# A change to a kernel

A Trainium2 kernel in Tile for eight cores. Each change is traced through the code before it is run; then its result is given, and at the end why.

## The inputs

From the reference program:

~~~python
D_MODEL = 2048
BATCH = 1
SEQ = 256
DEPTH = 2
MIX = D_MODEL
HALF = MIX // 2
HEAD_DIM = 128
N_HEADS = HALF // HEAD_DIM
POOL_WINDOWS = (2, 4, 8, 16)
POOL_GROUPS = len(POOL_WINDOWS)
POOL_GW = HALF // POOL_GROUPS
MOBA_BLOCK = 256
MOBA_TOPK = 3
MOBA_Q_CHUNK = 64
DSA_TOPK_MAX = 256
DSA_IDX_HEADS = 8
DSA_IDX_DIM = 64
DSA_Q_CHUNK = 128
CONV_WIDTH = 31
N_EVEN = (DEPTH + 1) // 2
N_ODD = DEPTH // 2
EVEN_WIDTHS = (HALF, HALF, HALF, HALF, MIX)
EVEN_IN = 4 * HALF + MIX
ODD_WIDTHS = (HALF, HALF, HALF, DSA_IDX_HEADS * DSA_IDX_DIM, DSA_IDX_HEADS, DSA_IDX_DIM, HALF, HALF, MIX)
ODD_IN = 5 * HALF + DSA_IDX_HEADS * DSA_IDX_DIM + DSA_IDX_HEADS + DSA_IDX_DIM + MIX
EPS = 1e-6
NEG_INF = -1e30
kernel_name = 'hybrid_pool_moba_dsa_conformer_trunk'
_drawn_inputs = setup_float32
def setup_float32(seed: int = 0) -> dict:
    key = jax.random.key(0)
    ks = jax.random.split(key, 18)
    f32 = jnp.float32
    def nrm(k, shape, s):
        return jax.random.normal(k, shape, f32) * s
    return {
        'x': nrm(ks[0], (BATCH, SEQ, D_MODEL), 1.0),
        'c': nrm(ks[1], (BATCH, D_MODEL), 1.0),
        'norm_g': 1.0 + nrm(ks[2], (DEPTH, D_MODEL), 0.02),
        'ada_w': nrm(ks[3], (DEPTH, D_MODEL, 3 * D_MODEL), 0.5 * D_MODEL ** -0.5),
        'ada_b': nrm(ks[4], (DEPTH, 3 * D_MODEL), 0.02),
        'w_out': nrm(ks[5], (DEPTH, MIX, D_MODEL), MIX ** -0.5),
        'ev_w_in': nrm(ks[6], (N_EVEN, D_MODEL, EVEN_IN), D_MODEL ** -0.5),
        'pool_w': nrm(ks[7], (N_EVEN, POOL_GROUPS, POOL_GW, POOL_GW), POOL_GW ** -0.5),
        'pool_scale': 1.0 + nrm(ks[8], (N_EVEN, HALF), 0.1),
        'moba_qn': 1.0 + nrm(ks[9], (N_EVEN, HEAD_DIM), 0.02),
        'moba_kn': 1.0 + nrm(ks[10], (N_EVEN, HEAD_DIM), 0.02),
        'od_w_in': nrm(ks[11], (N_ODD, D_MODEL, ODD_IN), D_MODEL ** -0.5),
        'dsa_qn': 1.0 + nrm(ks[12], (N_ODD, HEAD_DIM), 0.02),
        'dsa_kn': 1.0 + nrm(ks[13], (N_ODD, HEAD_DIM), 0.02),
        'conv_w': nrm(ks[14], (N_ODD, CONV_WIDTH, HALF), CONV_WIDTH ** -0.5),
        'conv_b': nrm(ks[15], (N_ODD, HALF), 0.02),
        'conv_ln_g': 1.0 + nrm(ks[16], (N_ODD, HALF), 0.02),
        'conv_ln_b': nrm(ks[17], (N_ODD, HALF), 0.02),
    }
def setup_float32(seed=0):
    import zlib
    import numpy as np
    out = dict(_drawn_inputs(seed))
    spreads = {}
    factors = {'norm_g': 5.089,
     'ada_b': 2.986,
     'pool_scale': 3.602,
     'moba_qn': 8.0,
     'moba_kn': 8.0,
     'dsa_qn': 8.0,
     'dsa_kn': 8.0,
     'conv_b': 8.0,
     'conv_ln_g': 8.0,
     'conv_ln_b': 8.0}
    for name, (base, spread) in spreads.items():
        noise = np.random.default_rng([zlib.crc32(name.encode()), seed]).standard_normal(out[name].shape)
        drawn = base * np.exp(spread * noise) if base else spread * noise
        out[name] = __import__('jax').numpy.asarray(drawn.astype(out[name].dtype))
    for name, factor in factors.items():
        out[name] = (out[name] * factor).astype(out[name].dtype)
    return out
def setup_inputs():
    return {k: jnp.asarray(v).astype(jnp.bfloat16) for k, v in setup_float32(0).items()}
~~~

## The kernel

This version passes the check below. Parts that the changes do not touch are left out, as marked.

~~~python
import contextlib
import math
import numpy as np
import concourse.bass as bass
from concourse import mybir
RG = [list(range(8))]
F32 = mybir.dt.float32
F32R = mybir.dt.float32r
F16 = mybir.dt.float16
BF16 = mybir.dt.bfloat16
AF = mybir.ActivationFunctionType
ALU = mybir.AluOpType
AX = mybir.AxisListType
C8 = ("core_a", "core_b", "hbm")
NEG = -1e30
YS = 1.0 / 16.0
XS = 1.0 / 16.0
def input_shard_spec():
    return {
        "norm_g": (None, C8),
        "w_out": (None, None, C8),
        "pool_w": (None, ("core_a", "core_b"), None, "hbm"),
        "pool_scale": (None, C8),
        "conv_w": (None, None, C8),
        "conv_b": (None, C8),
        "conv_ln_g": (None, C8),
        "conv_ln_b": (None, C8),
    }
def _tables():
    pos = np.arange(256)
    return np.where(pos[:, None] >= pos[None, :], 0.0, NEG).astype(np.float32).reshape(8, 32, 256)
def kernel(tc, ins, outs):
# ... lines 33 to 43 left out
    delt = np.tile(np.eye(32, dtype=np.float32), (4, 1))
    esel_d = nc.inline_tensor(esel.reshape(8, 256), name="tb_esel")
    delt_d = nc.inline_tensor(delt, name="tb_delt")
    sp, aq, gq = nc.sync, nc.scalar, nc.gpsimd
    PE, ACT, DVE, SPE = mybir.EngineType.PE, mybir.EngineType.Activation, mybir.EngineType.DVE, mybir.EngineType.SP
    pid = sp.partition_id()
    pida = aq.partition_id()
    pidv = nc.vector.partition_id()
    act = aq.activation
    V = nc.vector
    G = nc.gpsimd
    mm = nc.tensor.matmul
    SYNC = mybir.DependencyInfo(mybir.DependencyClass.Sync, mybir.DependencyReason.DATA)
    with (
        tc.tile_pool(name="sb", bufs=1) as sb,
        tc.tile_pool(name="wk", bufs=2) as wk,
        tc.tile_pool(name="ps", bufs=1, space=bass.MemoryType.PSUM) as ps,
        tc.manual_schedule(engines={PE, SPE, ACT, DVE}),
    ):
        def T(shape, dt, name, **k):
            return sb.tile(shape, dt, name=name, **k)
        def P(name, shape=(128, 512), dt=F32, tag="z", bufs=7):
            return ps.tile(list(shape), dt, name=name, tag=tag, bufs=bufs)
        wlog = []
        def wdma(dst, src, after=None, depth=3):
            i = sp.dma_start(out=dst, in_=src)
            if len(wlog) >= depth:
                tc.add_manual_dep(i.ins, wlog[-depth].ins.name, SYNC, reason="pace")
            if after is not None:
                tc.add_manual_dep(i.ins, after.ins.name, SYNC, reason="hold")
            wlog.append(i)
        ident = T([128, 128], F32, "ident")
        G.memset(ident[:], 1.0)
        G.affine_select(out=ident[:], in_=ident[:], pattern=[[-1, 128]], compare_op=ALU.is_equal, fill=0.0, base=0, channel_multiplier=1)
# ... lines 78 to 85 left out
        for t in range(2):
            G.dma_start(out=rows[20 + 6 * t : 26 + 6 * t, :], in_=abv[:, bass.ds(pidg * 256 + t * 128, 128)])
        G.dma_start(out=rows[16:20, :], in_=ins["norm_g"][:, :].rearrange("l (t p) -> (l t) p", p=128))
        x_n = [T([128, 2048], BF16, f"x_n{t}", tag=f"n{t}") for t in range(2)]
        for t in range(2):
            wdma(x_n[t][:], ins["x"][0, t * 128 : t * 128 + 128, :])
        nc.scalar.add_instruction(
            mybir.InstLoadActFuncSet(name=nc.get_next_instruction_name(), act_func_set_id=6, engine=ACT, ins=[], outs=[])
        )
        hcs = T([128, 2], F32, "hcs")
        aq.dma_start(out=hcs[:], in_=hc_d[bass.ds(pida, 1)].rearrange("o p c -> p (o c)"))
        rows2 = T([128, 128], BF16, "rows2")
        V.memset(rows2[:], 0.0)
        for i, nm in enumerate(("pool_scale", "moba_qn", "moba_kn", "dsa_qn", "dsa_kn", "conv_b", "conv_ln_g", "conv_ln_b")):
            G.dma_start(out=rows2[32 + i : 33 + i, :], in_=ins[nm][:, :])
        G.dma_start(out=rows2[40:71, :], in_=ins["conv_w"][0])
        ada = {}
        def ada_load(l, s, after=None, halves=(0, 1)):
            if halves[0] == 0:
                ada[l, s] = sb.tile([128, 16, 256], BF16, name=f"ada{l}{s}", tag="ada", bufs=3)
            src = ins["ada_w"][l].rearrange("(k p) n -> p k n", p=128)[:, :, bass.ds(pid * 256 + s * 2048, 256)]
            for h in halves:
                wdma(ada[l, s][:, h * 8 : h * 8 + 8, :], src[:, h * 8 : h * 8 + 8, :], after)
        ev = ins["ev_w_in"][0].rearrange("(k p) n -> p k n", p=128)
        od = ins["od_w_in"][0].rearrange("(k p) n -> p k n", p=128)
        wqk = T([128, 2, 16, 128], BF16, "wqk", tag="s8c")
        wu = T([128, 16, 256], BF16, "wu")
        wv = T([128, 16, 128], BF16, "wv", tag="s4b")
        wg = T([128, 2, 16, 128], BF16, "wg", tag="s8e")
        def ld(dst, src, off, n, after=None, halves=(0, 1)):
            for h in halves:
                wdma(dst[:, h * 8 : h * 8 + 8, :], src[:, h * 8 : h * 8 + 8, bass.ds(pid * n + off, n)], after)
        ada_load(0, 1)
        ld(wqk[:, 0], ev, 1024, 128, halves=(0,))
        ld(wqk[:, 1], ev, 2048, 128, halves=(0,))
        bias_s = T([128, 2, 256], BF16, "bias_s")
        band_s = T([128, 2, 256], F16, "band_s")
        pw = T([128, 2, 128], BF16, "pw")
        caus_s = T([32, 256], F32, "caus_s")
        esel_s = T([8, 256], F32, "esel_s")
        delt_s = T([128, 32], F32, "delt_s")
        eps = T([128, 1], F32, "eps")
        V.memset(eps[:], 1e-6)
        lnxs = T([128, 1], F32, "lnxs")
        V.memset(lnxs[:], -math.log(XS))
        lnxm = T([128, 1], F32, "lnxm")
        V.memset(lnxm[:], math.log(XS))
        lnys = T([128, 1], F32, "lnys")
        V.memset(lnys[:], math.log(YS))
        one_c = T([128, 1], F32, "one_c")
        V.memset(one_c[:], 1.0)
        wsrc = T([128, 512], BF16, "wsrc")
# ... lines 138 to 146 left out
        nwarm = [0]
        def warm(n):
            nwarm[0] += 1
            w = P(f"warm{nwarm[0]}")
            for _ in range(n):
                mm(w[:], ident_b[:], wsrc[:], start=True, stop=True)
        def sigmoid_of(dst, xc, lnf=None):
            act(dst, xc, AF.Exp, scale=-1.0)
            act(dst, dst, AF.Ln, bias=one_c[0 : dst.shape[0], :])
            if lnf is None:
                act(dst, dst, AF.Exp, scale=-1.0)
            else:
                act(dst, dst, AF.Exp, scale=-1.0, bias=lnf[:])
        class Exchange:
            open_block = None
            def __init__(self, outs):
                self.close()
                self.stack = contextlib.ExitStack()
                self.cc = self.stack.enter_context(tc.collective(replica_groups=RG, shared_outs=outs, sems=len(outs)))
                self.n = 0
                Exchange.open_block = self
            @staticmethod
            def close():
                if Exchange.open_block is not None:
                    Exchange.open_block.stack.close()
                    Exchange.open_block = None
            def send(self, dst, src, pattern="R p f -> S p R f", how="repeat"):
                sem = self.cc.sems[self.n]
                self.n += 1
                inc = self.cc.remote_dma_broadcast_einops(dst, src, remote_sem=sem, **{how: pattern})
                self.cc.wait_inc(sem, inc, acquire=[dst])
        warm(6)
        cp0 = P("cp0", (128, 16), BF16)
        nc.tensor.transpose(cp0[:], crow[:], ident_b[0:16, 0:16])
# ... lines 181 to 206 left out
        def copy_x(g, eng):
            eng(xT[:, 4 * g : 4 * g + 4, :], xps[g][:])
        mod = T([128, 2, 3, 2], F32, "mod")
        def ada_mm(l, s):
            pm = P(f"pm{l}{s}", (128, 2, 2), tag="pm", bufs=1)
            for t in range(2):
                for k in range(16):
                    mm(pm[:, t, :], ada[l, s][:, k, t * 128 : t * 128 + 128], cah[:, k, :], start=k == 0, stop=k == 15)
            return pm
        def ada_fin(l, s, pm):
            V.tensor_reduce(mod[:, l, s, :], pm[:], AX.X, ALU.add)
            o = 20 + l * 3 + s
            V.tensor_tensor(mod[:, l, s, :], mod[:, l, s, :], vec[:, o : o + 7 : 6], ALU.add)
        def ada_vec(l, s):
            ada_fin(l, s, ada_mm(l, s))
        def mk_a(dst, l):
            V.tensor_scalar(dst, mod[:, l, 1, :], XS, XS, ALU.mult, ALU.add)
            return V.tensor_tensor(dst, dst, vec[:, 16 + 2 * l : 18 + 2 * l], ALU.mult)
        def bcast_row(dst_ps, col2):
            for t in range(2):
                dg = wk.tile([128, 128], F32, name="dg", tag="dg")
                V.tensor_scalar(dg[:], ident[:], col2[:, t : t + 1], None, ALU.mult)
                mm(dst_ps[:, t * 128 : t * 128 + 128], ones[:], dg[:], start=True, stop=True)
        def stats(row_ps, col, l):
            lnv = wk.tile([128, 256], F32, name=f"lnv{l}", tag="lnv", bufs=1)
# ... lines 232 to 242 left out
        class Z:
            def __init__(self, nm, w, x, st):
                self.nm, self.w, self.x, self.st = nm, w, x, st
                self.z = P("z" + nm)
            def part(self, ks, first=True, x=None):
                for k in ks:
                    mm(self.z[:, 0:256], self.w[:, k, :], (x or self.x)(k)[:, 0:256], start=first and k == ks[0], stop=False)
                return self
            def whole(self, ks, first=True, last=True):
                for k in ks:
                    mm(self.z[:, 0:258], self.w[:, k, :], self.x(k)[:, 0:258], start=first and k == ks[0], stop=last and k == ks[-1])
                return self
            def shift(self):
                for k in range(16):
                    mm(self.z[:, 256:258], self.w[:, k, :], self.x(k)[:, 256:258], start=False, stop=k == 15)
                return self
            def bias(self):
                self.bp = wk.tile([128, 1], F32, name="bp" + self.nm, tag="bp")
                V.tensor_reduce(self.bp[:], self.z[:, 256:258], AX.X, ALU.add)
                return self
            def unscaled(self, dst):
                V.scalar_tensor_tensor(dst, self.st[0][:], self.bias().bp[:], self.z[:, 0:256], ALU.mult, ALU.add)
            def scaled(self):
                self.bias()
                t = wk.tile([128, 256], F32, name="zt" + self.nm, tag="zt")
                V.tensor_tensor(t[:], self.z[:, 0:256], self.st[1][:], ALU.mult)
                return t
        class QK:
            def __init__(self, src, nm, st):
                self.src, self.nm, self.sd2 = src, nm, st[3]
                self.sq = wk.tile([128, 256], F32R, name="sq" + nm, tag="sq")
                act(self.sq[:], src, AF.Square)
            def ssum(self):
                self.p = P("ssp" + self.nm)
                mm(self.p[:, 0:256], ones_r[:], self.sq[:], start=True, stop=False)
                mm(self.p[:, 0:256], ones_r[0:1, :], self.sd2[:], start=False, stop=True)
            def root(self):
                self.r = wk.tile([128, 256], F32, name="r" + self.nm, tag="qr")
                act(self.r[:], self.p[:, 0:256], AF.Ln, scale=1.0 / 128)
                act(self.r[:], self.r[:], AF.Exp, scale=-0.5)
            def fin(self, dst, col):
                self.root()
                V.scalar_tensor_tensor(dst, self.src, col, self.r[:], ALU.mult, ALU.mult)
        class Gate:
            def __init__(self, z, nm):
                t = z.scaled()
                self.c = T([128, 256], F32, "gc" + nm, tag="gc" + nm[1])
                self.s = T([128, 256], F32, "sg" + nm, tag="sg" + nm[1])
                V.tensor_scalar(self.c[:], t[:], z.bp[:], -40.0, ALU.add, ALU.max)
            def sig(self):
                sigmoid_of(self.s[:], self.c[:], lnys)
                return self
            def end(self):
                V.tensor_tensor(self.s[:], self.s[:], self.c[:], ALU.mult)
                return self.s[:]
        ada_vec(0, 1)
        mpay = T([128, 2], F32, "mpay")
        mp = mk_a(mpay[:], 0)
        mg = T([128, 8, 2], F32, "mg")
        bg = T([128, 8, 4], F16, "bg")
        ex = Exchange([mg[:], bg[:]])
        ex.send(mg[:], mpay[:])
        copy_x(0, V.tensor_copy)
        copy_x(1, nc.scalar.copy)
        copy_x(2, V.tensor_copy)
        copy_x(3, nc.scalar.copy)
        warm(10)
        sp.dma_start(out=caus_s[:], in_=caus_d[bass.ds(pid, 1)].rearrange("o q s -> q (o s)"))
        sp.dma_start(out=esel_s[:], in_=esel_d[:, :])
        sp.dma_start(out=delt_s[:], in_=delt_d[:, :])
        ld(wqk[:, 0], ev, 1024, 128, halves=(1,), after=mp)
        ld(wqk[:, 1], ev, 2048, 128, halves=(1,))
        ada_load(0, 0)
        ld(wg[:, 0], ev, 4096, 128)
        ld(wg[:, 1], ev, 5120, 128)
        for h in range(2):
            wdma(wu[:, h * 8 : h * 8 + 8, :], ev[:, h * 8 : h * 8 + 8, bass.ds((pid // 2) * 256, 256)])
        ld(wv, ev, 3072, 128)
        sp.dma_start(out=pw[:], in_=ins["pool_w"][0, 0].rearrange("(k p) n -> p k n", p=128))
        hh = T([128, 16, 258], F16, "hh", tag="s8b")
        hl = T([128, 16, 256], F16, "hl", tag="s8d")
        def mk_h(ks):
            for k in ks:
                A = mg[:, k // 2, k % 2 : k % 2 + 1]
                hi_k = act(hh[:, k, 0:256], xT[:, k, :], AF.Copy, scale=A)
                V.scalar_tensor_tensor(hl[:, k, :], xT[:, k, :], A, hh[:, k, 0:256], ALU.mult, ALU.subtract)
                if k == 0:
                    h0 = hi_k
            return h0
        xoT = T([128, 2, 256], F32, "xoT", tag="xoT")
        G.tensor_copy(xoT[:], xT[:, bass.ds(pidg * 2, 2), :])
        zqk = [Z("q0", wqk[:, 0], lambda k: hh[:, k, :], None), Z("k0", wqk[:, 1], lambda k: hh[:, k, :], None)]
        def qk_part(ks):
            for k in ks:
                for z in zqk:
                    mm(z.z[:, 0:256], z.w[:, k, :], hh[:, k, 0:256], start=k == 0, stop=False)
                    mm(z.z[:, 0:256], z.w[:, k, :], hl[:, k, :], start=False, stop=False)
        X0, X0l = lambda k: hh[:, k, :], lambda k: hl[:, k, :]
        h0 = mk_h(range(16))
        D = T([128, 2, 256], F32, "D", tag="sl")
        di = G.iota(D[:], [[-128, 2], [1, 256]], base=0, channel_multiplier=-1, allow_small_or_imprecise_dtypes=True)
        tc.add_manual_dep(di.ins, h0.ins.name, SYNC, reason="later")
        G.tensor_scalar(bias_s[:], D[:], hcs[:, 0:1], None, ALU.mult)
        G.affine_select(out=bias_s[:], in_=bias_s[:], pattern=[[128, 2], [-1, 256]], compare_op=ALU.is_ge, fill=NEG, base=0, channel_multiplier=1)
        rw = T([128, 256], F32, "rw", tag="tD")
        ri = G.iota(rw[:], [[1, 256]], base=1, channel_multiplier=0, allow_small_or_imprecise_dtypes=True)
        tc.add_manual_dep(ri.ins, h0.ins.name, SYNC, reason="later")
        G.tensor_scalar(rw[:], rw[:], hcs[:, 1:2], None, ALU.min)
# ... lines 351 to 358 left out
        V.tensor_tensor(bpay[:, :, 1], mod[:, 0, 0, :], bpay[:, :, 0], ALU.subtract)
        ex.send(bg[:], bpay[:].rearrange("p a b -> p (a b)"))
        qk_part(range(12, 16))
        st0 = stats(rp[:, 0:256], ssq[:], 0)
# ... lines 363 to 366 left out
        for t in range(2):
            di = G.tensor_scalar(D[:, t, :], D[:, t, :], hcs[:, 1:2], None, ALU.is_lt)
            tc.add_manual_dep(di.ins, b0.ins.name, SYNC, reason="later")
            G.tensor_tensor(D[:, t, :], D[:, t, :], rw[:], ALU.mult)
        G.affine_select(out=D[:], in_=D[:], pattern=[[-128, 2], [1, 256]], compare_op=ALU.is_ge, fill=0.0, base=0, channel_multiplier=-1)
# ... lines 372 to 374 left out
        yg0 = [T([128, 8, 256], F16, f"yg0{j}", tag=f"n{j}") for j in range(2)]
        ey0 = Exchange([yg0[0][:], yg0[1][:]])
        vp2 = P("vp2", (128, 128), BF16)
        nc.tensor.transpose(vp2[:], rows2[:], ident_b[:])
# ... lines 379 to 386 left out
        wo = [T([128, 16, 256], BF16, "wo0"), None]
        def wo_load(l, halves=(0, 1), after=None):
            if l:
                wo[1] = T([128, 16, 256], BF16, "wo1", tag="s8e")
            src = ins["w_out"][l].rearrange("(k p) n -> p k n", p=128)
            for h in halves:
                wdma(wo[l][:, h * 8 : h * 8 + 8, :], src[:, h * 8 : h * 8 + 8, :], after)
        ada_load(0, 2)
        ada_load(1, 1)
        wo_load(0)
        class Att:
            def __init__(self, nm, qT, kT):
                self.nm, self.qT, self.kT = nm, qT, kT
                self.pT = T([128, 2, 256], F16, "pT" + nm, tag="pT")
                self.s, self.p = [], []
            def scores(self, last=True):
                for t in range(2):
                    n = 128 * (t + 1)
                    s = P(f"s{self.nm}{t}")
                    mm(s[:, 0:n], self.qT[:, t * 128 : t * 128 + 128], self.kT[:, 0:n], start=True, stop=False)
                    mm(s[:, 0:n], ident_b[:], bias_s[:, t, 0:n], start=False, stop=last)
                    self.s.append(s)
            def mask(self, m):
                for t in range(2):
                    n = 128 * (t + 1)
                    mm(self.s[t][:, 0:n], idn[:], m[:, t, 0:n], start=False, stop=True)
            def softmax(self):
                self.st = []
                for t in range(2):
                    n = 128 * (t + 1)
                    s = self.s[t]
                    st = wk.tile([128, 4], F32, name=f"st{self.nm}{t}", tag="st")
                    V.tensor_reduce(st[:, 0:1], s[:, 0:n], AX.X, ALU.max, negate=True)
                    p = wk.tile([128, 256], F16, name=f"p{self.nm}{t}", tag="p")
                    act(p[:, 0:n], s[:, 0:n], AF.Exp, bias=st[:, 0:1], accum_out=st[:, 1:2])
                    self.p.append(p)
                    self.st.append(st)
            def norm(self):
                for t in range(2):
                    n = 128 * (t + 1)
                    st, p = self.st[t], self.p[t]
                    V.reciprocal(st[:, 2:3], st[:, 1:2])
                    V.tensor_scalar(p[:, 0:n], p[:, 0:n], st[:, 2:3], None, ALU.mult)
            def transp(self, cpy=V.tensor_copy):
                for t in range(2):
                    pp = P(f"pp{self.nm}{t}", (128, 2, 128), F16)
                    for u in range(t + 1):
                        nc.tensor.transpose(pp[:, u, :], self.p[t][:, u * 128 : u * 128 + 128], ident_h[:])
                    cpy(self.pT[:, 0 : t + 1, t * 128 : t * 128 + 128], pp[:, 0 : t + 1, :])
            def out(self, v):
                o = P("o" + self.nm)
                for t in range(2):
                    for u in range(t + 1):
                        mm(o[:, t * 128 : t * 128 + 128], v[:, u, :], self.pT[:, u, t * 128 : t * 128 + 128], start=u == 0, stop=u == t)
                return o
# ... lines 442 to 449 left out
        def mk_diag(js):
            for j in js:
                V.tensor_scalar(diag[:, j, :], ident_b[:], vec2[:, 40 + j : 41 + j], None, ALU.mult)
# ... lines 453 to 455 left out
        zg01.whole(range(16))
        for i, d in enumerate((qT0, kT0)):
            nqk[i].ssum()
            nqk[i].fin(d[:], qs[:, i : i + 1])
        us = T([128, 2, 2, 256], F16, "us")
        def u_rows(t):
            zu = P(f"zu{t}")
            for k in range(16):
                mm(zu[:, 0:256], hh[:, k, t * 128 : t * 128 + 128], wu[:, k, :], start=k == 0, stop=k == 15)
            return zu
        def u_out(t, zu):
            act(us[:, 0, t, :], zu[:, 0:256], AF.Copy, scale=st0[2][:, t : t + 1])
            V.scalar_tensor_tensor(us[:, 1, t, :], zu[:, 0:256], st0[2][:, t : t + 1], us[:, 0, t, :], ALU.mult, ALU.subtract)
# ... lines 469 to 485 left out
        for t in range(2):
            if t == 1:
                dT = T([128, 2, 2, 256], F16, "dT", tag="dT")
                dp = P("dp")
                for c in range(2):
                    for i in range(2):
                        for u in range(2):
                            mm(dp[:, c * 256 : c * 256 + 256], us[:, i, u, c * 128 : c * 128 + 128], band_s[:, u, :], start=i + u == 0, stop=i + u == 2)
                nc.scalar.copy(dT[:, 0].rearrange("p a b -> p (a b)"), dp[:])
                V.tensor_tensor(dT[:, 1].rearrange("p a b -> p (a b)"), dp[:], dT[:, 0].rearrange("p a b -> p (a b)"), ALU.subtract)
            for k in range(16):
# ... lines 497 to 503 left out
        y00 = V.scalar_tensor_tensor(ypay0[0][:], yp[:, 0:256], vec2[:, 32:33], sg00, ALU.mult, ALU.mult)
        ey0.send(yg0[0][:], ypay0[0][:])
        bvp = P("bvp0")
        for k in range(16):
            mm(bvp[:, 0:2], wv[:, k, :], hh[:, k, 256:258], start=k == 0, stop=k == 15)
        bv0 = T([128, 1], F32, "bv0")
        V.tensor_reduce(bv0[:], bvp[:, 0:2], AX.X, ALU.add)
        o0 = a0.out(vs)
        y01 = V.scalar_tensor_tensor(ypay0[1][:], o0[:, 0:256], bv0[:], sg01, ALU.add, ALU.mult)
        ey0.send(yg0[1][:], ypay0[1][:])
        warm(2)
        ada_vec(0, 2)
        gate0 = T([128, 2], F32, "gate0")
        V.tensor_scalar(gate0[:], mod[:, 0, 2, :], 1.0 / YS, None, ALU.mult)
        warm(2)
        ada_vec(1, 1)
        A1 = T([128, 2], F32, "A1")
        mk_a(A1[:], 1)
        warm(1)
        mk_diag(range(16, 31))
        xos = [P("xo0"), P("xo1")]
        for f in range(2):
            for r in range(8):
                mm(xos[f][:, 0:256], wo[0][:, r, f * 128 : f * 128 + 128], yg0[0][:, r, :], start=r == 0, stop=False)
        wix = T([128, 2, 648], BF16, "wix")
        wz = T([128, 5, 16, 128], BF16, "wz", tag="s20")
        wzg = T([128, 2, 16, 128], BF16, "wzg", tag="s8d")
        wdma(wix[:, :, 0:584], od[:, bass.ds(pid * 2, 2), 3072:3656], after=y01)
        sp.dma_start(out=wix[:, :, 584:648], in_=od[:, bass.ds(pid * 2, 2), 3592:3656])
        ada_load(1, 0)
        x1 = T([128, 2, 256], F32, "x1")
        sq1 = T([128, 2, 256], F32R, "sq1", tag="sl")
        xhi = [T([128, 256], F16, f"xhi{f}") for f in range(2)]
        xlo = T([128, 2, 256], F16, "xlo")
        blo = T([128, 2, 2], F16, "blo")
        xgh2 = T([128, 2, 8, 258], F16, "xgh", tag="h01")
        xgh = [xgh2[:, f] for f in range(2)]
        bg1 = T([128, 8, 4], F16, "bg1")
        sqg = T([8, 256], F32, "sqg")
        qpr = T([128, 8, 192], F32, "qpr", tag="h23")
        bsg = T([128, 8, 6], F32, "bsg")
        kig = T([128, 8, 32], F32, "kig")
        mkg = T([32, 8, 256], BF16, "mkg", tag="s4")
        clg = T([8, 512], F32, "clg")
        ex1 = Exchange([xgh[0][:, :, 0:256], xgh[1][:, :, 0:256], sqg[:], qpr[:], bg1[:], bsg[:], kig[:], clg[:], mkg[:]])
        CT = [(0, 128), (128, 128), (256, 128), (384, 128), (520, 128), (512, 128)]
        pay = T([128, 8, 192], F32, "pay", tag="s8b")
        G.memset(pay[:, :, 160:192], 0.0)
        bsum = T([128, 6], F32, "bsum")
        G.memset(bsum[:], 0.0)
        zix = []
        def idx(f, lo):
            src = xlo[:, f, :] if lo else xhi[f][:]
            for j, (c, m) in enumerate(CT):
                mm(zix[j // 2][0:m, j % 2 * 256 : j % 2 * 256 + 256], wix[:, f, c : c + m], src, start=f + lo + j % 2 == 0, stop=f + lo == 2 and j % 2 == 1)
        for f in range(2):
            for r in range(8):
                mm(xos[f][:, 0:256], wo[0][:, 8 + r, f * 128 : f * 128 + 128], yg0[1][:, r, :], start=False, stop=r == 7)
            V.scalar_tensor_tensor(x1[:, f, :], xos[f][:, 0:256], gate0[:, f : f + 1], xoT[:, f, :], ALU.mult, ALU.add)
            xi = act(xhi[f][:], x1[:, f, :], AF.Copy, scale=A1[:, f : f + 1])
            ex1.send(xgh[f][:, :, 0:256], xhi[f][:])
            act(sq1[:, f, :], x1[:, f, :], AF.Square)
        zix += [P(f"zix{i}") for i in range(3)]
        sqp = P("sqp")
        for f in range(2):
            V.scalar_tensor_tensor(xlo[:, f, :], x1[:, f, :], A1[:, f : f + 1], xhi[f][:], ALU.mult, ALU.subtract)
        idx(0, 0)
        idx(0, 1)
        for f in range(2):
            mm(sqp[0:1, 0:256], ones_r[:, 0:1], sq1[:, f, :], start=f == 0, stop=f == 1)
        idx(1, 0)
        idx(1, 1)
        sqr = T([1, 256], F32, "sqr")
        sqi = nc.scalar.copy(sqr[:], sqp[0:1, 0:256])
        ex1.send(sqg[:], sqr[:], "R p f -> S (R p) f")
        nc.scalar.copy(pay[:, :, 0:64].rearrange("p s (j q) -> p j s q", j=2), zix[0][:].rearrange("p (j s q) -> p j s q", j=2, s=8))
        V.tensor_copy(pay[:, :, 64:128].rearrange("p s (j q) -> p j s q", j=2), zix[1][:].rearrange("p (j s q) -> p j s q", j=2, s=8))
        nc.scalar.copy(pay[:, :, 128:160], zix[2][:, 0:256].rearrange("p (s q) -> p s q", s=8))
        V.tensor_copy(pay[0:8, :, 160:192], zix[2][0:8, 256:512].rearrange("p (s q) -> p s q", s=8))
        ex1.send(qpr[:], pay[:], "R p S f -> S p R f", "rearrange")
        ada_vec(1, 0)
        V.tensor_copy(blo[:, :, 0], mod[:, 1, 0, :])
        xl = V.tensor_tensor(blo[:, :, 1], mod[:, 1, 0, :], blo[:, :, 0], ALU.subtract)
        ex1.send(bg1[:], blo[:].rearrange("p a b -> p (a b)"))
        x1n = T([128, 2, 256], F32, "x1n", tag="xoT")
        xnp = P("xnp", (128, 2, 256))
        for t in range(2):
            for f in range(2):
                nc.tensor.transpose(xnp[:, t, f * 128 : f * 128 + 128], x1[:, f, t * 128 : t * 128 + 128], ident[:])
        nc.scalar.copy(x1n[:], xnp[:])
        warm(4)
        bix = P("bix")
        for j, (c, m) in enumerate(CT):
            for f in range(2):
                mm(bix[0:m, 2 * j : 2 * j + 2], wix[:, f, c : c + m], blo[:, f, :], start=j + f == 0, stop=j + f == 6)
        V.tensor_reduce(bsum[:, 0:5], bix[:, 0:10].rearrange("p (j b) -> p j b", b=2), AX.X, ALU.add)
        bsi = V.tensor_reduce(bsum[0:8, 5:6], bix[0:8, 10:12], AX.X, ALU.add)
        ex1.send(bsg[:], bsum[:])
        Q = T([128, 8, 32], F32, "Q")
        G.memset(Q[:], 0.0)
        ZO = {"q": 0, "k": 1024, "v": 2048, "ga": 3656, "gb": 4680, "g0": 5704, "g1": 6728}
        ZI = {"gb": 0, "ga": 1, "q": 2, "k": 3, "v": 4, "g0": 5, "g1": 6}
        def ldz(nm, **k):
            ld(wz[:, ZI[nm]] if ZI[nm] < 5 else wzg[:, ZI[nm] - 5], od, ZO[nm], 128, **k)
        ldz("gb", halves=(0,))
        ldz("gb", after=sqi, halves=(1,))
        ldz("ga", after=bsi)
        for f in range(2):
            V.tensor_copy(xgh[f][:, :, 256:258], bg1[:, :, 2 * f : 2 * f + 2])
        rcp = P("rcp")
        for t in range(2):
            mm(rcp[:, t : t + 1], sqg[:, t * 128 : t * 128 + 128], ones[0:8, 0:1], start=True, stop=True)
        stp = P("stp")
        mm(stp[:, 0:256], ones[0:8, :], sqg[:], start=True, stop=True)
        st1 = stats(stp[:, 0:256], rcp[:, 0:2], 1)
        sd1, rs1, rsc = st1[0], st1[1], st1[2]
        sdo = T([128, 32], F32, "sdo")
        nc.scalar.copy(sdo[:], sd1[:, bass.ds(pida * 32, 32)])
        rso = T([128, 32], F32, "rso")
        nc.scalar.copy(rso[:], rs1[:, bass.ds(pida * 32, 32)])
        KS = [range(8), range(8, 16)]
        def Z1(nm):
            w = wz[:, ZI[nm]] if ZI[nm] < 5 else wzg[:, ZI[nm] - 5]
            z = Z("1" + nm, w, lambda k: xgh[k % 2][:, k // 2, :], st1)
            z.half = lambda f: z.whole(KS[f], first=f == 0, last=f == 1)
            return z
        class Lift:
            def __init__(self, z):
                self.st = z.st
                self.t = wk.tile([128, 258], F32, name="lz" + z.nm, tag="lz")
                nc.scalar.copy(self.t[:], z.z[:, 0:258])
                self.b = wk.tile([128, 1], F32, name="lb" + z.nm, tag="lb")
                G.tensor_tensor(self.b[:], self.t[:, 256:257], self.t[:, 257:258], ALU.add)
            def unscaled(self, dst):
                G.tensor_scalar(dst, self.st[0][:], self.b[:], None, ALU.mult)
                G.tensor_tensor(dst, dst, self.t[:, 0:256], ALU.add)
            def scaled(self):
                G.tensor_tensor(self.t[:, 0:256], self.t[:, 0:256], self.st[1][:], ALU.mult)
                G.tensor_scalar(self.t[:, 0:256], self.t[:, 0:256], self.b[:], None, ALU.add)
                return self.t[:, 0:256]
        wsel = T([128, 2, 32], F32, "wsel")
        zgb, zga = Z1("gb"), Z1("ga")
        zgb.part(KS[0]).part(KS[1], first=False)
        for k in range(16):
            mm(zgb.z[:, 256:258], zgb.w[:, k, :], bg1[:, k // 2, k % 2 * 2 : k % 2 * 2 + 2], start=False, stop=k == 15)
        qsum = T([128, 198], F32, "qsum")
        V.tensor_reduce(qsum[:, 192:198], bsg[:].rearrange("p r f -> p f r"), AX.X, ALU.add)
        V.tensor_reduce(qsum[:, 128:160], qpr[:, :, 128:160].rearrange("p r f -> p f r"), AX.X, ALU.add)
        kio = T([128, 32], F32, "kio")
        V.scalar_tensor_tensor(kio[:], sdo[:], qsum[:, 196:197], qsum[:, 128:160], ALU.mult, ALU.add)
        kii = V.tensor_tensor(kio[:], kio[:], rso[:], ALU.mult)
        ex1.send(kig[:], kio[:])
        gbc = T([128, 256], F32, "gbc", tag="tC")
        V.tensor_scalar(gbc[:], zgb.scaled()[:], zgb.bp[:], -40.0, ALU.add, ALU.max)
        eg = T([128, 256], F32, "eg", tag="tD")
        sigmoid_of(eg[:], gbc[:])
        V.tensor_reduce(qsum[:, 160:192], qpr[:, :, 160:192].rearrange("p r f -> p f r"), AX.X, ALU.add)
        qsi = V.tensor_reduce(qsum[:, 0:128], qpr[:, :, 0:128].rearrange("p r f -> p f r"), AX.X, ALU.add)
        for nm in ("q", "k", "v", "g1"):
            ldz(nm, after=kii)
        ldz("g0")
        qb = T([128, 4, 32], F32, "qb")
        V.tensor_tensor(qb[:], sdo[:].unsqueeze(1).to_broadcast([128, 4, 32]), qsum[:, 192:196].unsqueeze(2).to_broadcast([128, 4, 32]), ALU.mult)
        for h in range(2):
            hs = slice(64 * h, 64 * h + 64)
            V.tensor_tensor(Q[hs, h : h + 7 : 2, :], qb[hs], qsum[hs, 0:128].rearrange("p (a b) -> p a b", a=4), ALU.add)
        wi_own = T([8, 32], F32, "wi_own")
        V.scalar_tensor_tensor(wi_own[:], sdo[0:8, :], qsum[0:8, 197:198], qsum[0:8, 160:192], ALU.mult, ALU.add)
        warm(2)
        zga.half(0).half(1)
        V.tensor_tensor(eg[:], eg[:], rs1[:], ALU.mult)
        up = T([128, 286], F16, "up")
        V.memset(up[:, 0:30], 0.0)
        zga.bias()
        V.scalar_tensor_tensor(gbc[:], sd1[:], zga.bp[:], zga.z[:, 0:256], ALU.mult, ALU.add)
        V.tensor_tensor(up[:, 30:286], gbc[:], eg[:], ALU.mult)
        lg = T([128, 2, 256], F32, "lg", tag="sl")
        for a in range(2):
            lp = P(f"lp{a}")
            mm(lp[:, 0:256], Q[:, a * 4 : a * 4 + 4, :].rearrange("p a b -> p (a b)"), kig[:].rearrange("p a b -> p (a b)"), start=True, stop=True)
            act(lg[:, a, :], lp[:, 0:256], AF.Relu)
        wp2 = P("wp2")
        for a in range(2):
            mm(wp2[:, a * 32 : a * 32 + 32], esel_s[:, a * 128 : a * 128 + 128], wi_own[:], start=True, stop=True)
        zq1 = Z1("q").half(0)
        for a in range(2):
            V.tensor_tensor(wsel[:, a, :], wp2[:, a * 32 : a * 32 + 32], delt_s[:], ALU.mult)
        scp = P("scp")
        for a in range(2):
            mm(scp[0:32, 0:256], wsel[:, a, :], lg[:, a, :], start=a == 0, stop=a == 1)
        score = T([32, 256], F32, "score")
        V.tensor_tensor(score[:], scp[0:32, 0:256], caus_s[:], ALU.add)
        work = T([32, 256], F32, "work")
        for i in range(8):
            src = work if i else score
            m8 = wk.tile([32, 8], F32, name=f"m8{i}", tag="m8")
            V.max(m8[:], src[:])
            V.match_replace(work[:], m8[:], src[:], -3.0e38)
        mskb = T([32, 256], BF16, "mskb")
        mki = V.tensor_tensor(mskb[:], work[:], score[:], ALU.is_equal)
# ... lines 704 to 724 left out
        clp = P("clp")
        mm(clp[0:1, :], ones_r[:, 0:1], cv[:], start=True, stop=True)
        zk1.half(1)
        clr = T([1, 512], F32, "clr")
        cli = nc.scalar.copy(clr[:], clp[0:1, :])
        act(cvf[:], cp[:, 0:256], AF.Identity, bias=vec2[:, 37:38])
        ex1.send(clg[:], clr[:], "R p f -> S (R p) f")
        ex1.send(mkg[:], mskb[:])
        ada_load(1, 2, after=mki, halves=(0,))
        msk = T([128, 2, 256], BF16, "msk", tag="dT")
        for rr in range(4):
            sp.dma_start(out=msk[32 * rr : 32 * rr + 32, :, :], in_=mkg[:, rr : rr + 5 : 4, :])
        ada_load(1, 2, halves=(1,))
        wo_load(1)
        yg1 = [T([128, 8, 256], F16, f"yg1{j}", tag=f"n{j}") for j in range(2)]
        ey1 = Exchange([yg1[1][:], yg1[0][:]])
        zk1.unscaled(kz[:])
        nk = QK(kz[:], "k1", st1)
# ... lines 743 to 745 left out
        def v_rows(t):
            for f in range(2):
                for r in range(8):
                    mm(zv1[:, t * 128 : t * 128 + 128], xgh[f][:, r, t * 128 : t * 128 + 128], wv1[:, 2 * r + f, :], start=(f, r) == (0, 0), stop=(f, r) == (1, 7))
        v_rows(0)
        ctp = P("ctp")
        mm(ctp[:], ones[0:8, :], clg[:], start=True, stop=True)
        nk.ssum()
        nk.fin(kT1[:], qs[:, 3:4])
        v_rows(1)
        warm(2)
        mu = T([128, 256], F32, "mu")
        act(mu[:], ctp[:, 0:256], AF.Copy, scale=1.0 / 1024)
# ... lines 759 to 774 left out
        V.scalar_tensor_tensor(yn[:], yn[:], vec2[:, 38:39], va[:], ALU.mult, ALU.mult)
        V.tensor_scalar(yn[:], yn[:], vec2[:, 39:40], -40.0, ALU.add, ALU.max)
        yc = T([128, 256], F32, "yc")
        act(yc[:], yn[:], AF.Exp, scale=-1.0)
# ... lines 779 to 783 left out
        a1.norm()
        V.tensor_tensor(yc[:], g11.s[:], yc[:], ALU.add)
        act(yc[:], yc[:], AF.Exp, scale=-1.0, bias=lnys[:])
        ypay1 = [T([128, 256], F16, f"ypay1{j}") for j in range(2)]
        zg0 = Z1("g0").half(0).half(1)
        a1.transp(nc.scalar.copy)
        bvp = P("bvp")
        for f in range(2):
            for r in range(8):
                mm(bvp[:, 0:2], wv1[:, 2 * r + f, :], xgh[f][:, r, 256:258], start=(f, r) == (0, 0), stop=(f, r) == (1, 7))
        bv = T([128, 1], F32, "bv")
        g10 = Gate(zg0, "10").sig()
        V.tensor_tensor(ypay1[1][:], yn[:], yc[:], ALU.mult)
        ey1.send(yg1[1][:], ypay1[1][:])
        V.tensor_reduce(bv[:], bvp[:, 0:2], AX.X, ALU.add)
        pm12 = ada_mm(1, 2)
        o1 = a1.out(vn)
        warm(5)
        oc = T([128, 256], F32, "oc", tag="tC")
        V.scalar_tensor_tensor(oc[:], o1[:, 0:256], bv[:], g10.c[:], ALU.add, ALU.mult)
        ada_fin(1, 2, pm12)
        gate1 = T([128, 2], F32, "gate1")
        V.tensor_scalar(gate1[:], mod[:, 1, 2, :], 1.0 / YS, None, ALU.mult)
        gp = P("gp")
        bcast_row(gp[:, 0:256], gate1)
        gb1 = T([128, 256], F32, "gb1")
        V.tensor_tensor(ypay1[0][:], oc[:], g10.s[:], ALU.mult)
        ey1.send(yg1[0][:], ypay1[0][:])
        nc.scalar.copy(gb1[:], gp[:, 0:256])
        warm(2)
        og2 = T([128, 2, 8, 256], BF16, "og", tag="h01")
        og = [og2[:, t] for t in range(2)]
        eo = Exchange([og[0], og[1]])
        xf = [P("xf0"), P("xf1")]
        for t in range(2):
            for r in range(8):
                mm(xf[t][:, 0:256], yg1[1][:, r, t * 128 : t * 128 + 128], wo[1][:, 8 + r, :], start=r == 0, stop=False)
        ov = outs[0][0].rearrange("(t p) (r n) -> p t r n", p=128, n=256)
        for t in range(2):
            for r in range(8):
                mm(xf[t][:, 0:256], yg1[0][:, r, t * 128 : t * 128 + 128], wo[1][:, r, :], start=False, stop=r == 7)
            tt = wk.tile([128, 256], F32, name="tt", tag="zt")
            V.tensor_tensor(tt[:], xf[t][:, 0:256], gb1[:], ALU.mult)
            opay = T([128, 256], BF16, f"opay{t}")
            V.tensor_tensor(opay[:], tt[:], x1n[:, t, :], ALU.add)
            eo.send(og[t], opay[:])
        Exchange.close()
        for t in range(2):
            sp.dma_start(out=ov[:, t], in_=og[t])
~~~

## The check

Each version is built for the chip and then run in the instruction-level simulator with its race detector on. The run must end, and the outputs must be finite and agree with the reference within bounds. A version can fail by a data race, a semaphore race, a deadlock, NaN or inf, wrong values, a read of memory that it has not written, or a refusal by the build. The simulator fills memory that was never written with NaN and refuses most reads of bytes that still belong to an earlier tile. Tile gives a tile its slot at its first write; tiles of one tag take their slots in the order in which the code first writes them, while other ready work may be reordered; a deadlock over slots is found when the kernel is built.

## Change 1, to the kernel above

~~~diff
--- before.py
+++ after.py
@@ -122,7 +122,7 @@
         band_s = T([128, 2, 256], F16, "band_s")
         pw = T([128, 2, 128], BF16, "pw")
         caus_s = T([32, 256], F32, "caus_s")
-        esel_s = T([8, 256], F32, "esel_s")
+        esel_s = T([128, 256], F32, "esel_s")
         delt_s = T([128, 32], F32, "delt_s")
         eps = T([128, 1], F32, "eps")
         V.memset(eps[:], 1e-6)
@@ -308,7 +308,7 @@
         copy_x(3, nc.scalar.copy)
         warm(10)
         sp.dma_start(out=caus_s[:], in_=caus_d[bass.ds(pid, 1)].rearrange("o q s -> q (o s)"))
-        sp.dma_start(out=esel_s[:], in_=esel_d[:, :])
+        sp.dma_start(out=esel_s[64:72, :], in_=esel_d[:, :])
         sp.dma_start(out=delt_s[:], in_=delt_d[:, :])
         ld(wqk[:, 0], ev, 1024, 128, halves=(1,), after=mp)
         ld(wqk[:, 1], ev, 2048, 128, halves=(1,))
@@ -525,11 +525,12 @@
         for f in range(2):
             for r in range(8):
                 mm(xos[f][:, 0:256], wo[0][:, r, f * 128 : f * 128 + 128], yg0[0][:, r, :], start=r == 0, stop=False)
-        wix = T([128, 2, 648], BF16, "wix")
+        wix = T([128, 2, 584], BF16, "wix")
         wz = T([128, 5, 16, 128], BF16, "wz", tag="s20")
         wzg = T([128, 2, 16, 128], BF16, "wzg", tag="s8d")
-        wdma(wix[:, :, 0:584], od[:, bass.ds(pid * 2, 2), 3072:3656], after=y01)
-        sp.dma_start(out=wix[:, :, 584:648], in_=od[:, bass.ds(pid * 2, 2), 3592:3656])
+        wdma(wix[:, :, 0:512], od[:, bass.ds(pid * 2, 2), 3072:3584], after=y01)
+        sp.dma_start(out=wix[:, :, 512:576], in_=od[:, bass.ds(pid * 2, 2), 3592:3656])
+        sp.dma_start(out=wix[:, :, 576:584], in_=od[:, bass.ds(pid * 2, 2), 3584:3592])
         ada_load(1, 0)
         x1 = T([128, 2, 256], F32, "x1")
         sq1 = T([128, 2, 256], F32R, "sq1", tag="sl")
@@ -540,22 +541,22 @@
         xgh = [xgh2[:, f] for f in range(2)]
         bg1 = T([128, 8, 4], F16, "bg1")
         sqg = T([8, 256], F32, "sqg")
-        qpr = T([128, 8, 192], F32, "qpr", tag="h23")
-        bsg = T([128, 8, 6], F32, "bsg")
+        qpr = T([128, 8, 160], F32, "qpr", tag="h23")
+        bsg = T([128, 8, 5], F32, "bsg")
         kig = T([128, 8, 32], F32, "kig")
         mkg = T([32, 8, 256], BF16, "mkg", tag="s4")
         clg = T([8, 512], F32, "clg")
-        ex1 = Exchange([xgh[0][:, :, 0:256], xgh[1][:, :, 0:256], sqg[:], qpr[:], bg1[:], bsg[:], kig[:], clg[:], mkg[:]])
-        CT = [(0, 128), (128, 128), (256, 128), (384, 128), (520, 128), (512, 128)]
-        pay = T([128, 8, 192], F32, "pay", tag="s8b")
-        G.memset(pay[:, :, 160:192], 0.0)
-        bsum = T([128, 6], F32, "bsum")
+        ex1 = Exchange([xgh[0][:, :, 0:256], xgh[1][:, :, 0:256], sqg[:], qpr[:], bg1[:], bsg[:], kig[0:64], kig[64:128], clg[:], mkg[:]])
+        CT = [(0, 128), (128, 128), (256, 128), (384, 128), (512, 72)]
+        pay = T([128, 8, 160], F32, "pay", tag="s8b")
+        G.memset(pay[64:128, :, 128:160], 0.0)
+        bsum = T([128, 5], F32, "bsum")
         G.memset(bsum[:], 0.0)
         zix = []
         def idx(f, lo):
             src = xlo[:, f, :] if lo else xhi[f][:]
             for j, (c, m) in enumerate(CT):
-                mm(zix[j // 2][0:m, j % 2 * 256 : j % 2 * 256 + 256], wix[:, f, c : c + m], src, start=f + lo + j % 2 == 0, stop=f + lo == 2 and j % 2 == 1)
+                mm(zix[j // 2][0:m, j % 2 * 256 : j % 2 * 256 + 256], wix[:, f, c : c + m], src, start=f + lo + j % 2 == 0, stop=f + lo == 2 and (j % 2 == 1 or j == 4))
         for f in range(2):
             for r in range(8):
                 mm(xos[f][:, 0:256], wo[0][:, 8 + r, f * 128 : f * 128 + 128], yg0[1][:, r, :], start=False, stop=r == 7)
@@ -578,8 +579,7 @@
         ex1.send(sqg[:], sqr[:], "R p f -> S (R p) f")
         nc.scalar.copy(pay[:, :, 0:64].rearrange("p s (j q) -> p j s q", j=2), zix[0][:].rearrange("p (j s q) -> p j s q", j=2, s=8))
         V.tensor_copy(pay[:, :, 64:128].rearrange("p s (j q) -> p j s q", j=2), zix[1][:].rearrange("p (j s q) -> p j s q", j=2, s=8))
-        nc.scalar.copy(pay[:, :, 128:160], zix[2][:, 0:256].rearrange("p (s q) -> p s q", s=8))
-        V.tensor_copy(pay[0:8, :, 160:192], zix[2][0:8, 256:512].rearrange("p (s q) -> p s q", s=8))
+        nc.scalar.copy(pay[0:72, :, 128:160], zix[2][0:72, 0:256].rearrange("p (s q) -> p s q", s=8))
         ex1.send(qpr[:], pay[:], "R p S f -> S p R f", "rearrange")
         ada_vec(1, 0)
         V.tensor_copy(blo[:, :, 0], mod[:, 1, 0, :])
@@ -593,11 +593,11 @@
         nc.scalar.copy(x1n[:], xnp[:])
         warm(4)
         bix = P("bix")
-        for j, (c, m) in enumerate(CT):
+        for j, (c, m) in sorted(enumerate(CT), key=lambda e: (e[0] + 1) % 5):
             for f in range(2):
-                mm(bix[0:m, 2 * j : 2 * j + 2], wix[:, f, c : c + m], blo[:, f, :], start=j + f == 0, stop=j + f == 6)
-        V.tensor_reduce(bsum[:, 0:5], bix[:, 0:10].rearrange("p (j b) -> p j b", b=2), AX.X, ALU.add)
-        bsi = V.tensor_reduce(bsum[0:8, 5:6], bix[0:8, 10:12], AX.X, ALU.add)
+                mm(bix[0:m, 2 * j : 2 * j + 2], wix[:, f, c : c + m], blo[:, f, :], start=j == 4 and f == 0, stop=j == 3 and f == 1)
+        V.tensor_reduce(bsum[:, 0:4], bix[:, 0:8].rearrange("p (j b) -> p j b", b=2), AX.X, ALU.add)
+        bsi = V.tensor_reduce(bsum[0:72, 4:5], bix[0:72, 8:10], AX.X, ALU.add)
         ex1.send(bsg[:], bsum[:])
         Q = T([128, 8, 32], F32, "Q")
         G.memset(Q[:], 0.0)
@@ -646,29 +646,28 @@
         zgb.part(KS[0]).part(KS[1], first=False)
         for k in range(16):
             mm(zgb.z[:, 256:258], zgb.w[:, k, :], bg1[:, k // 2, k % 2 * 2 : k % 2 * 2 + 2], start=False, stop=k == 15)
-        qsum = T([128, 198], F32, "qsum")
-        V.tensor_reduce(qsum[:, 192:198], bsg[:].rearrange("p r f -> p f r"), AX.X, ALU.add)
+        qsum = T([128, 160], F32, "qsum")
+        bs = T([128, 5], F32, "bs")
+        V.tensor_reduce(bs[:], bsg[:].rearrange("p r f -> p f r"), AX.X, ALU.add)
         V.tensor_reduce(qsum[:, 128:160], qpr[:, :, 128:160].rearrange("p r f -> p f r"), AX.X, ALU.add)
         kio = T([128, 32], F32, "kio")
-        V.scalar_tensor_tensor(kio[:], sdo[:], qsum[:, 196:197], qsum[:, 128:160], ALU.mult, ALU.add)
-        kii = V.tensor_tensor(kio[:], kio[:], rso[:], ALU.mult)
-        ex1.send(kig[:], kio[:])
+        V.scalar_tensor_tensor(kio[0:72], sdo[0:72], bs[0:72, 4:5], qsum[0:72, 128:160], ALU.mult, ALU.add)
+        kii = V.tensor_tensor(kio[0:64], kio[0:64], rso[0:64], ALU.mult)
+        for h in range(2):
+            ex1.send(kig[64 * h : 64 * h + 64], kio[0:64])
         gbc = T([128, 256], F32, "gbc", tag="tC")
         V.tensor_scalar(gbc[:], zgb.scaled()[:], zgb.bp[:], -40.0, ALU.add, ALU.max)
         eg = T([128, 256], F32, "eg", tag="tD")
         sigmoid_of(eg[:], gbc[:])
-        V.tensor_reduce(qsum[:, 160:192], qpr[:, :, 160:192].rearrange("p r f -> p f r"), AX.X, ALU.add)
         qsi = V.tensor_reduce(qsum[:, 0:128], qpr[:, :, 0:128].rearrange("p r f -> p f r"), AX.X, ALU.add)
         for nm in ("q", "k", "v", "g1"):
             ldz(nm, after=kii)
         ldz("g0")
         qb = T([128, 4, 32], F32, "qb")
-        V.tensor_tensor(qb[:], sdo[:].unsqueeze(1).to_broadcast([128, 4, 32]), qsum[:, 192:196].unsqueeze(2).to_broadcast([128, 4, 32]), ALU.mult)
+        V.tensor_tensor(qb[:], sdo[:].unsqueeze(1).to_broadcast([128, 4, 32]), bs[:, 0:4].unsqueeze(2).to_broadcast([128, 4, 32]), ALU.mult)
         for h in range(2):
             hs = slice(64 * h, 64 * h + 64)
             V.tensor_tensor(Q[hs, h : h + 7 : 2, :], qb[hs], qsum[hs, 0:128].rearrange("p (a b) -> p a b", a=4), ALU.add)
-        wi_own = T([8, 32], F32, "wi_own")
-        V.scalar_tensor_tensor(wi_own[:], sdo[0:8, :], qsum[0:8, 197:198], qsum[0:8, 160:192], ALU.mult, ALU.add)
         warm(2)
         zga.half(0).half(1)
         V.tensor_tensor(eg[:], eg[:], rs1[:], ALU.mult)
@@ -684,7 +683,7 @@
             act(lg[:, a, :], lp[:, 0:256], AF.Relu)
         wp2 = P("wp2")
         for a in range(2):
-            mm(wp2[:, a * 32 : a * 32 + 32], esel_s[:, a * 128 : a * 128 + 128], wi_own[:], start=True, stop=True)
+            mm(wp2[:, a * 32 : a * 32 + 32], esel_s[64:72, a * 128 : a * 128 + 128], kio[64:72, :], start=True, stop=True)
         zq1 = Z1("q").half(0)
         for a in range(2):
             V.tensor_tensor(wsel[:, a, :], wp2[:, a * 32 : a * 32 + 32], delt_s[:], ALU.mult)
~~~

### Trace

1. Hunks in order.
 - `esel_s` grows to [128, 256] fp32; its load goes to partitions 64:72.
 - `wix` shrinks from 648 to 584 columns, loaded by three DMAs (512, 64, 8 columns).
 - `qpr` has 160 columns, `bsg` 5; `kig` is exchanged as two halves, so `ex1` lists ten outputs.
 - `CT` has five entries, the last `(512, 72)`; `pay` and `bsum` shrink; the `pay` memset covers partitions 64:128.
 - `idx` changes its stop flag; the `pay` copies from `zix[2]` become one over 72 partitions.
 - `bix` is computed in a new order with new start and stop flags, reduced in two parts.
 - `bs` is new and `qsum` has 160 columns; `kio` also holds the eight index weights at 64:72; `wi_own` goes away.
 - `wp2` reads `esel_s[64:72]` and `kio[64:72]`.

2. Column layout of `wix`. The old copy took 3072:3656, so 512:520 were index weights (3584:3592) and 520:584 the index keys (3592:3656). Now 512:576 receives 3592:3656 and 576:584 receives 3584:3592. Entry `(512, 72)` therefore gives keys on output rows 0..63 and weights on 64..71. 512 + 64 + 8 = 584, so every column read is written. The first DMA keeps `after=y01`.

3. Does `zix[2]` start its rows correctly? For j = 4, start is `f + lo + 0 == 0`, true at `idx(0, 0)` only, with 72 rows. Every later matmul on it uses the same 72 rows and columns 0:256. Stop falls at f + lo = 2, j = 4. The reader takes `zix[2][0:72, 0:256]`. The group closes over its own rows.

4. Is `pay` fully written? Columns 0:128 come from `zix[0]` and `zix[1]` on 128 partitions. Columns 128:160 get zeros on 64:128, then values on 0:72. The overlap 64:72 is a tracked write-after-write between GpSimd and ScalarE, which Tile orders by a semaphore. The send covers [128, 8, 160], matching `qpr`.

5. Semaphores of `ex1`. Sends in code order are xgh[0], xgh[1], sqg, qpr, bg1, bsg, kig low, kig high, clg, mkg: n = 0..9. The list has ten entries in that order, with `sems=len(outs)` = 10. Each send uses `self.cc.sems[self.n]` once.

6. Now `bix`. The loop is `sorted(enumerate(CT), key=lambda e: (e[0] + 1) % 5)`. Keys: j=0 gives 1, 1 gives 2, 2 gives 3, 3 gives 4, 4 gives 0. The order is 4, 0, 1, 2, 3.
 First trip: j=4, f=0, writes `bix[0:72, 8:10]`, start=True.
 Second: j=4, f=1, same region, start=False.
 Third: j=0, f=0, writes `bix[0:128, 0:2]`, start=False.
 Last: j=3, f=1, writes `bix[0:128, 6:8]`, stop=True.
 No later matmul carries start.

7. Which bits does that one start clear? The Trainium skill's page "PSUM — Partial Sum Buffer" says a `first_mm` matmul clears the 2 KiB bank only on the 32-partition quadrants it writes. For M = 72 that is ceil(72/32)·32 = 96 partitions, 0..95. Quadrant 96..127 keeps its bits. The third trip writes rows 96..127 without start, so it adds wherever an earlier matmul left the bit set. Before the change j=0 came first with 128 rows and cleared all four quadrants.

8. Are those bits set? Tag `z` has seven slots. First writes leading to `bix`: xo0, xo1, zix0, zix1, zix2, sqp, xnp, the tile of `warm(4)`, bix. Seven before the warm tile is xo0; seven before `bix` is xo1. With slots going round, `bix` takes the bank of xo1, which wrote `xos[1][:, 0:256]` on all 128 partitions; its own start cleared the bank and its writes set the bits of columns 0..255. Columns 0..7 of quadrant 3 are therefore set and hold the finished f=1 sums of the first output projection. Even another slot would come from a user of the tag; zix0, zix1 and warm also write all 128 rows over these columns.

9. What follows? Rows 96..127 of `bix[:, 0:8]` become bias plus stale projection values. `V.tensor_reduce(bsum[:, 0:4], bix[:, 0:8]...)` adds two such columns per j. The bytes it reads were written by matmuls of this tile, so that DVE read is of written memory. `bsum` is sent to all cores, `bs` adds eight polluted partials, and `qb` puts sd·`bs` into `Q` for `hs = 64:128`. Half the dimensions of every odd index head are off. The stale values are finite sums, so no NaN arises from them.

10. Does it matter to the output? `score` decides which 64 keys (8 rounds of `V.max`) survive per query. Biases moved by unrelated numbers shift the ranking near the cut for later queries, so `mskb` gains and loses keys. The query and key norms are scaled by 8 each, so the softmax is peaked, and a lost strong key changes a row greatly. The hi/lo split of x for `idx` also suggests how little index error is affordable.

11. Remaining places. `bsum[0:72, 4:5]` reads rows cleared by the start, and rows 72..127 of that column are the memset's zeros. `kio[0:72]` is written before `kii` scales only 0:64; weights stay unscaled by `rso`, as `wi_own` did. The two sends copy `kio[0:64]` into both halves of `kig`, which `lp` reads over 128 partitions: same contents as the duplicated columns gave.

12. `wp2`: both operands start at partition 64 with K = 8, one row tile, and `esel_s[64:72]` is exactly what the DMA wrote. Its two starts clear bits, not data, their writes go to disjoint columns, and nothing accumulates later. Legal and complete.

13. Weighing. Only the `bix` start is at fault, and the printed order makes it fixed on every schedule. An accumulate onto another tile's bytes might be refused as a stale read, but the first visible effect expected is finite wrong index biases, then a wrong key mask and outputs beyond the bounds. The forecast is wrong values.

Verdict before the run: it gives wrong values (chance of passing: 13 in 100).

### Result

The version read memory that it had not written, or went out of bounds.

~~~text
concourse.bass_interp.WorkerFailure: Worker process crashed during simulation: 1 (exit code 1), 2 (exit code 1), 3 (exit code 1), 4 (exit code 1), 5 (exit code 1), 6 (exit code 1), 7 (exit code 1), 8 (exit code 1)
Worker 1 raised RuntimeError: Attempt to read data for psum tensor bix_1079 (id: 44) accessed memory that's potentially conflicting with
- xo1_919 (line 66, id: 36)
(The other workers' errors are in this exception's `raised`, and on stderr.)
~~~

## Why change 1 failed

Another version passed the same check. Against the failing version:

~~~diff
--- before.py
+++ after.py
@@ -593,9 +593,9 @@
         nc.scalar.copy(x1n[:], xnp[:])
         warm(4)
         bix = P("bix")
-        for j, (c, m) in sorted(enumerate(CT), key=lambda e: (e[0] + 1) % 5):
+        for j, (c, m) in [(j, CT[j]) for j in (0, 4, 1, 2, 3)]:
             for f in range(2):
-                mm(bix[0:m, 2 * j : 2 * j + 2], wix[:, f, c : c + m], blo[:, f, :], start=j == 4 and f == 0, stop=j == 3 and f == 1)
+                mm(bix[0:m, 2 * j : 2 * j + 2], wix[:, f, c : c + m], blo[:, f, :], start=j + f == 0, stop=j == 3 and f == 1)
         V.tensor_reduce(bsum[:, 0:4], bix[:, 0:8].rearrange("p (j b) -> p j b", b=2), AX.X, ALU.add)
         bsi = V.tensor_reduce(bsum[0:72, 4:5], bix[0:72, 8:10], AX.X, ALU.add)
         ex1.send(bsg[:], bsum[:])
@@ -809,7 +809,6 @@
         V.tensor_tensor(ypay1[0][:], oc[:], g10.s[:], ALU.mult)
         ey1.send(yg1[0][:], ypay1[0][:])
         nc.scalar.copy(gb1[:], gp[:, 0:256])
-        warm(2)
         og2 = T([128, 2, 8, 256], BF16, "og", tag="h01")
         og = [og2[:, t] for t in range(2)]
         eo = Exchange([og[0], og[1]])
~~~

The message names a read of `bix` that meets bytes of `xo1`, an earlier tile of tag `z`. In the failing order the first matmul into `bix` is j = 4, f = 0, on `bix[0:72, 8:10]`, and it alone carries start. By the Trainium skill's PSUM page, `first_mm` clears the written-bits of the bank only on the quadrants written: 72 rows round up to 96, so partitions 96..127 keep theirs.

`xo1` wrote `xos[1][:, 0:256]` on all 128 partitions of that bank, so those bits stand on columns 0..255. The third trip, j = 0, f = 0, writes `bix[0:128, 0:2]` with start False and must add to the old sums on rows 96..127. The message gives no instruction, but apart from its matmuls only the two `V.tensor_reduce` calls read `bix`. They read bytes that this tile's matmuls had written, and the repair leaves them unchanged, so the refused read is that accumulation.

The repair's order `(0, 4, 1, 2, 3)` with `start=j + f == 0` puts a 128-row matmul first. It clears all four quadrants, so every later column finds its bits clear and overwrites. This is a cure, not a silencing. The passing version also drops a `warm(2)`, but that stands after every use of `bix` and cannot change its slot or its matmuls.

On a chip the same accumulation onto stale sums would happen, giving wrong biases in `bsum` with no error, so harm follows from the skill page; it was not run on one.

The trace in hindsight. Steps 6 to 8 found the cause and the tile, `xo1`. Steps 9 and 13 chose the wrong symptom. Step 9 says "that DVE read is of written memory" and looked only at `V.tensor_reduce`; it never treated the accumulating matmul itself as a read of its destination. Step 13 raised the refusal, "might be refused as a stale read", then set it aside without a reason. The check's own text says the simulator "refuses most reads of bytes that still belong to an earlier tile". The add on rows 96..127 is such a read, met long before any output is compared, so the refusal came first. Step 10's argument about key ranking was not reached by the run.

Step 8's fallback claim, that any other slot "would come from a user of the tag" with these bits set, checked only three named tiles and was not needed. Its count of seven back to `xo1` agrees with the message.

To carry over. When matmuls sharing one PSUM bank under a single start are reordered, check that the one carrying start writes every quadrant the later ones write. Where it does not, the later matmul accumulates on the former tile's bytes wherever their written-bits are still set, and under this check that counts as a read of another tile's memory before it counts as a wrong value.
